# A change to a kernel

A Trainium2 kernel in Tile for eight cores. Each change is traced through the code before it is run; then its result is given, and at the end why.

## The inputs

From the reference program:

~~~python
D_MODEL = 2048
BATCH = 1
SEQ = 256
DEPTH = 1
HEAD_DIM = 128
A_HEADS = 8
DIL_PATTERNS = ((128, 1), (512, 4), (2048, 16))
B_Q_HEADS = 8
B_KV_HEADS = 2
GRID_W = 64
ROPE_THETA = 10000.0
Q_BLOCK = 128
NORM_EPS = 1e-6
PEER_HEADS = 8
PEER_N_KEYS = 128
PEER_N_EXPERTS = PEER_N_KEYS * PEER_N_KEYS
PEER_QUERY_DIM = 256
PEER_TOPK = 16
TOKEN_BLOCK = 128
A_WIDTH = A_HEADS * HEAD_DIM
B_Q_WIDTH = B_Q_HEADS * HEAD_DIM
B_KV_WIDTH = B_KV_HEADS * HEAD_DIM
MIX_WIDTH = A_WIDTH + B_Q_WIDTH
IN_COLS = 3 * A_WIDTH + B_Q_WIDTH + 2 * B_KV_WIDTH
kernel_name = "hybrid_dilated_gqa_peer_encoder"
_drawn_inputs = setup_float32
def setup_float32(seed: int = 0) -> dict:
    key = jax.random.key(0)
    ks = jax.random.split(key, 12)
    f32 = jnp.float32
    x = jax.random.normal(ks[0], (BATCH, SEQ, D_MODEL), f32)
    norm1_g = 1.0 + 0.02 * jax.random.normal(ks[1], (DEPTH, D_MODEL), f32)
    w_in = jax.random.normal(ks[2], (DEPTH, D_MODEL, IN_COLS), f32) * D_MODEL ** -0.5
    q_norm_g = 1.0 + 0.02 * jax.random.normal(ks[3], (DEPTH, HEAD_DIM), f32)
    k_norm_g = 1.0 + 0.02 * jax.random.normal(ks[4], (DEPTH, HEAD_DIM), f32)
    w_out = jax.random.normal(ks[5], (DEPTH, MIX_WIDTH, D_MODEL), f32) * MIX_WIDTH ** -0.5
    norm2_g = 1.0 + 0.02 * jax.random.normal(ks[6], (DEPTH, D_MODEL), f32)
    peer_w_query = jax.random.normal(ks[7], (DEPTH, D_MODEL, PEER_HEADS * PEER_QUERY_DIM), f32) * D_MODEL ** -0.5
    peer_sub_keys = jax.random.normal(ks[8], (DEPTH, PEER_HEADS, 2, PEER_N_KEYS, PEER_QUERY_DIM // 2), f32) * (PEER_QUERY_DIM // 2) ** -0.5
    peer_u = jax.random.normal(ks[9], (DEPTH, PEER_N_EXPERTS, D_MODEL), f32) * D_MODEL ** -0.5
    peer_v = jax.random.normal(ks[10], (DEPTH, PEER_N_EXPERTS, D_MODEL), f32) * PEER_HEADS ** -0.5
    final_norm_g = 1.0 + 0.02 * jax.random.normal(ks[11], (D_MODEL,), f32)
    return {"x": x, "norm1_g": norm1_g, "w_in": w_in, "q_norm_g": q_norm_g,
            "k_norm_g": k_norm_g, "w_out": w_out, "norm2_g": norm2_g,
            "peer_w_query": peer_w_query, "peer_sub_keys": peer_sub_keys,
            "peer_u": peer_u, "peer_v": peer_v, "final_norm_g": final_norm_g}
def setup_float32(seed=0):
    import zlib
    import numpy as np
    out = dict(_drawn_inputs(seed))
    spreads = {}
    factors = {'norm1_g': 3.409,
     'q_norm_g': 7.441,
     'k_norm_g': 8.0,
     'final_norm_g': 8.462,
     'norm2_g': 7.006}
    for name, (base, spread) in spreads.items():
        noise = np.random.default_rng([zlib.crc32(name.encode()), seed]).standard_normal(out[name].shape)
        drawn = base * np.exp(spread * noise) if base else spread * noise
        out[name] = __import__('jax').numpy.asarray(drawn.astype(out[name].dtype))
    for name, factor in factors.items():
        out[name] = (out[name] * factor).astype(out[name].dtype)
    return out
def setup_inputs():
    return {k: jnp.asarray(v).astype(jnp.bfloat16) for k, v in setup_float32(0).items()}
~~~

## The kernel

This version passes the check below. Parts that the changes do not touch are left out, as marked.

~~~python
import math
import ml_dtypes
import numpy as np
import concourse.bass as bass
from concourse import mybir
BF = mybir.dt.bfloat16
F32 = mybir.dt.float32
I32 = mybir.dt.int32
U32 = mybir.dt.uint32
FR = mybir.dt.float32r
A = mybir.AluOpType
AF = mybir.ActivationFunctionType
AX = mybir.AxisListType
G = [list(range(8))]
KB = 1024
EPS = 1e-6
SC = 128 ** -0.5
def input_shard_spec():
    return {
        "peer_u": (None, ("core_a", "core_b", "hbm"), None),
        "peer_v": (None, ("core_a", "core_b", "hbm"), None),
    }
def _consts():
    i = np.arange(128)
    ident = np.eye(128)
    iota = np.tile(i[None, :], (128, 1))
    mask = (i[:, None] // 8 == i[None, :] // 8).astype(np.float32)
    sel = [(i[None, :] == 2 * i[:, None] + j - 128 * h).astype(np.float32) for h in range(2) for j in range(2)]
    cb = np.concatenate([ident, iota, mask] + sel, axis=1).astype(ml_dtypes.bfloat16)
# ... lines 30 to 40 left out
    bias = np.stack([lm - 2.0 ** -(h + 1.0) * d for h in range(8)])
    bias = bias.reshape(8, 2, 128, 256).transpose(0, 2, 1, 3).reshape(8, 128, 512)
    bhi = bias.astype(ml_dtypes.bfloat16)
    bias = np.concatenate([bhi, (bias - bhi.astype(np.float64)).astype(ml_dtypes.bfloat16)], axis=2)
    codes = []
# ... lines 46 to 48 left out
    codes = np.tile(np.array(codes, dtype=np.int32)[None, :], (128, 1))
    return cb, rope, np.ascontiguousarray(bias), np.ascontiguousarray(codes)
SEG = ((0, 1, 16), (1, 2, 8), (2, 4, 5), (4, 8, 3), (8, 16, 1))
MAN = {mybir.EngineType.PE, mybir.EngineType.DVE, mybir.EngineType.Activation}
NC = sum((b - a) * n for a, b, n in SEG)
def exchange(tc, out, in_, stream=None, **kw):
    with tc.collective(replica_groups=G, shared_outs=[out], sems=1, stream=stream) as cc:
        (r,) = cc.sems
        n = cc.remote_dma_broadcast_einops(out, in_, remote_sem=r, **kw)
        cc.wait_inc(r, n, acquire=[out])
def kernel(tc, ins, outs):
# ... lines 60 to 67 left out
    with tc.sbuf_pool(name="big", bufs=1) as big, tc.sbuf_pool(name="sm", bufs=1) as sm, tc.psum_pool(name="ps", bufs=8) as pp:
        def ps(shape=(128, 512), dt=F32):
            return pp.tile(list(shape), dt, name="ps", tag="ps")
        def at(kb, shape, dt, name):
            return big.tile(list(shape), dt, name=name, offset=int(kb * KB))
        def st(shape, dt, name):
            return sm.tile(list(shape), dt, name=name)
        UT = [at(4 * i, [128, 8, 128, 2], BF, f"ut{i}") for i in range(16)]
# ... lines 76 to 92 left out
        bias = at(26, [128, 2, 2, 256], BF, "bias")
# ... lines 94 to 96 left out
        x1t = [at(168 + 4 * t, [128, 8, 2, 128], BF, f"x1t{t}") for t in range(2)]
        cb = st([128, 7, 128], BF, "cb")
        g1n = st([16, 128], BF, "g1n")
        g2c = st([128, 2], BF, "g2c")
        def dep(x, y, sync=True):
            c = mybir.DependencyClass.Sync if sync else mybir.DependencyClass.NoSync
            tc.add_manual_dep(x.ins, y.ins.name, mybir.DependencyInfo(c, mybir.DependencyReason.DATA), reason="order")
# ... lines 104 to 113 left out
        def load_w(w, c0):
            for h in range(4):
                nc.sync.dma_start(out=w[:, 4 * h:4 * h + 4], in_=wi[:, 4 * h:4 * h + 4, bass.ds(pid * 128 + c0, 128)])
# ... lines 117 to 123 left out
        load_w(wva, 2048)
        nc.sync.dma_start(out=bias[:], in_=bias_d[bass.ds(pid, 1)].rearrange("a p (h b c) -> (a p) h b c", h=2, b=2))
        for t in range(2):
            nc.sync.dma_start(out=xs[:, t], in_=ins["x"][0, 128 * t:128 * t + 128, bass.ds(pid * 256, 256)])
# ... lines 128 to 133 left out
        for q in range(8):
            nc.sync.dma_start(out=wq[:, q], in_=wqv[:, q, :, :, bass.ds(pid * 256, 256)])
        nc.sync.dma_start(out=cb[:, 1:7], in_=cbv[:, 1:7])
        def load_u(i, gate=None):
            u = at(64 + 4 * i, [128, 4, 512], BF, f"u{i}")
            ul = ins["peer_u"][0, 128 * i:128 * i + 128].rearrange("(c el) (a f) -> el a c f", el=32, a=4)
            for a in range(4):
                d = nc.sync.dma_start(out=u[32 * a:32 * a + 32], in_=ul[:, a])
                if gate is not None:
                    dep(d, gate)
            return u
        def trans_u(i, u):
            uu = u[:].rearrange("p c f -> p (c f)").bitcast(U32).rearrange("p (c b q i) -> p q c b i", c=4, b=2, q=8)
            nc.vector.transpose(out=UT[i][:].rearrange("p q e j -> p (q e j)").bitcast(U32).rearrange("p (q c e) -> p q c e", q=8, c=4), in_=uu)
        us = [load_u(i) for i in range(1)]
        idb = cb[:, 0]
        idf = st([128, 128], F32, "idf")
        ones = st([128, 128], F32, "ones")
# ... lines 152 to 160 left out
        wzs = st([128, 128], BF, "wzs")
        nc.gpsimd.memset(wzs[:], 0.0)
        def warm(n, src=None):
            p = ps()
            for _ in range(n):
                if src is None:
                    nc.tensor.matmul(p[:], lhsT=wz[:, 0:128], rhs=wz[:], start=True, stop=True)
                else:
                    nc.tensor.matmul(p[:, 0:256], lhsT=wzs[:], rhs=src, start=True, stop=True)
        def rstd_of(ms, name, w=2, eps=True):
            if eps:
                m = st([ms.shape[0], w], F32, name + "m")
                nc.gpsimd.tensor_scalar(out=m[:], in0=ms, scalar1=EPS, scalar2=None, op0=A.add)
                ms = m[:]
            r = st([ms.shape[0], w], F32, name)
            nc.gpsimd.tensor_tensor(out=r[:], in0=ms, in1=nhalf[0:ms.shape[0], 0:w], op=A.pow)
            return r
        def diag(col, name):
            dg = at(24, [128, 2, 128], F32, name + "d") if name == "r1b" else st([128, 2, 128], F32, name + "d")
            for t in range(2):
                nc.vector.tensor_scalar(out=dg[:, t], in0=idf[:], scalar1=col[:, t:t + 1], scalar2=None, op0=A.mult)
            return dg
        def rowcast(col, name, dg):
            p = ps()
            nc.tensor.matmul(p[:, 0:256], lhsT=ones[:], rhs=dg[:].rearrange("p t n -> p (t n)"), start=True, stop=True)
            r = at(42, [128, 256], F32, name) if name == "r1b" else st([128, 256], F32, name)
            nc.scalar.copy(out=r[:], in_=p[:, 0:256])
            return r
# ... lines 189 to 195 left out
        def pt_hi(p, w, n, k):
            for t in range(2):
                nc.tensor.matmul(p[t], lhsT=xhi[:, k, 128 * t:128 * t + 128], rhs=w[:, k], start=k == 0 and t == 0, stop=False, skip_group_check=True)
        def pt_lo(p, w, n, k):
            for t in range(2):
                nc.tensor.matmul(p[t], lhsT=xlo[:, k, 128 * t:128 * t + 128], rhs=w[:, k], start=False, stop=k == 15, skip_group_check=True)
# ... lines 202 to 240 left out
        def hd_pass(p, w, x, first, last):
            for k in range(16):
                nc.tensor.matmul(p[:, 0:256], lhsT=w[:, k], rhs=x[:, k], start=first and k == 0, stop=last and k == 15)
# ... lines 244 to 259 left out
        def rope_tr(i, ropd):
            p = ps()
            for t in range(2):
                nc.tensor.transpose(p[:, 128 * t:128 * t + 128], ropd[:, t], idf[:])
            qt = at(22 + i, [128, 256], FR, f"bT{i}")
            nc.scalar.copy(out=qt[:], in_=p[:, 0:256])
            qkT[i] = qt
        mixr = []
        mo_src = []
        def scores(s, qT, kT, bz):
            for t in range(2):
                if bz:
                    for h in range(2):
                        nc.tensor.matmul(s[t][:, 0:256], lhsT=idb, rhs=bias[:, h, t], start=h == 0, stop=False)
            for t in range(2):
                yield nc.tensor.matmul(s[t][:, 0:256], lhsT=qT[:, 128 * t:128 * t + 128], rhs=kT[:], start=not bz, stop=True)
        def softmax_a(s):
            mx = st([128, 2], F32, "mxB")
            pe = at(20, [128, 2, 256], BF, "peB")
            sm_ = st([128, 2], F32, "smB")
            for t in range(2):
                sv = s[t][:, 0:256]
                nc.vector.tensor_reduce(out=mx[:, t:t + 1], in_=sv, axis=AX.X, op=A.max, negate=True)
            for t in range(2):
                nc.scalar.activation(out=pe[:, t], in_=s[t][:, 0:256], func=AF.Exp, bias=mx[:, t:t + 1], scale=1.0, accum_out=sm_[:, t:t + 1])
            return pe, sm_
        def softmax_b(a, pe, sm_):
            rc = st([128, 2], F32, "rc" + "AB"[a])
            for t in range(2):
                nc.vector.reciprocal(out=rc[:, t:t + 1], in_=sm_[:, t:t + 1])
                nc.vector.tensor_scalar(out=pe[:, t], in0=pe[:, t], scalar1=rc[:, t:t + 1], scalar2=None, op0=A.mult)
        def tr_p(a, pe):
            p = ps((128, 2, 256), BF)
            for t in range(2):
                for kt in range(2):
                    nc.tensor.transpose(p[:, kt, 128 * t:128 * t + 128], pe[:, t, 128 * kt:128 * kt + 128], idb)
            pT = at(59, [128, 2, 256], BF, "pTA") if a == 0 else at(21, [128, 2, 256], BF, "pTB")
            nc.vector.tensor_copy(out=pT[:], in_=p[:])
            return pT
        def attend(a, pT, v):
            name = "AB"[a]
            o = ps()
            for kt in range(2):
                nc.tensor.matmul(o[:, 0:256], lhsT=v[:, kt], rhs=pT[:, kt], start=kt == 0, stop=kt == 1)
            mo = st([128, 256], BF, "mo" + name)
            g = nc.scalar.copy(out=mo[:], in_=o[:, 0:256])
            mo_src.append(mo[:])
            mr = at(128 + 4 * a, [128, 8, 256], BF, "mr" + name)
            exchange(tc, mr[:], mo[:], stream="m" + name, repeat="R p t -> S p R t")
            mixr.append((a, mr))
            return g
# ... lines 311 to 315 left out
        with tc.manual_schedule(engines=MAN):
# ... lines 317 to 343 left out
            sA = [ps(), ps()]
            scA = scores(sA, qaT, kaT, True)
            for k in range(8, 16):
                nc.tensor.matmul(pqa[:, 0:256], lhsT=wqa[:, k], rhs=xlo[:, k], start=False, stop=k == 15)
            nc.vector.tensor_tensor(out=qaT[:], in0=pqa[:, 0:256], in1=r1b[:], op=A.mult)
            pTB = tr_p(1, eB[0])
            for _ in scA:
# ... lines 351 to 355 left out
            for t in range(2):
                nc.vector.tensor_reduce(out=mxA[:, t:t + 1], in_=sA[t][:, 0:256], axis=AX.X, op=A.max, negate=True)
            for t in range(2):
                nc.scalar.activation(out=peA[t][:], in_=sA[t][:, 0:256], func=AF.Exp, bias=mxA[:, t:t + 1], scale=1.0, accum_out=smA[:, t:t + 1])
            gate1 = attend(1, pTB, vb)
            pva = ps()
            for t in range(2):
                for k in range(16):
                    nc.tensor.matmul(pva[:, 128 * t:128 * t + 128], lhsT=xhi[:, k, 128 * t:128 * t + 128], rhs=wva[:, k], start=k == 0, stop=k == 15)
            for t in range(2):
                nc.vector.reciprocal(out=rcA[:, t:t + 1], in_=smA[:, t:t + 1])
                nc.vector.tensor_scalar(out=peA[t][:], in0=peA[t][:], scalar1=rcA[:, t:t + 1], scalar2=None, op0=A.mult)
            for t in range(2):
                nc.scalar.activation(out=va[:, t], in_=pva[:, 128 * t:128 * t + 128], func=AF.Copy, scale=r1[:, t:t + 1])
            mrA = []
            for t in range(2):
# ... lines 372 to 379 left out
                mo = st([128, 128], BF, f"moA{t}")
                gate0 = nc.scalar.copy(out=mo[:], in_=o[:, 0:128])
                mr = at(128 + 2 * t, [128, 8, 128], BF, f"mrA{t}")
                exchange(tc, mr[:], mo[:], stream=f"mA{t}", repeat="R p t -> S p R t")
                mrA.append(mr)
        us += [load_u(i, gate0) for i in range(1, 3)]
        g2f = st([128, 2], F32, "g2f")
        nc.gpsimd.tensor_copy(out=g2f[:], in_=g2c[:])
        iotai = st([128, 128], I32, "iotai")
        nc.gpsimd.iota(iotai[:], pattern=[[1, 128]], base=0, channel_multiplier=0)
        msk = st([128, 3], I32, "msk")
        for c, v in enumerate((-128, -256, 127)):
            nc.gpsimd.iota(msk[:, c:c + 1], pattern=[[0, 1]], base=v, channel_multiplier=0)
        m15 = st([128, 2], I32, "m15")
        for c, v in enumerate((240, 15)):
            nc.gpsimd.iota(m15[:, c:c + 1], pattern=[[0, 1]], base=v, channel_multiplier=0)
        io16 = st([128, 2, 16], F32, "io16")
        for c, v in enumerate((16, 1)):
            nc.gpsimd.iota(io16[:, c], pattern=[[v, 16]], base=0, channel_multiplier=0, allow_small_or_imprecise_dtypes=True)
        codes = st([128, NC], I32, "codes")
        nc.sync.dma_start(out=codes[:], in_=codes_d[:])
        fgb = at(176, [128, 256], BF, "fgb")
        x1b = st([128, 2, 256], BF, "x1b")
        x1q = at(60, [128, 2, 256], BF, "x1q")
        hT = at(144, [128, 16, 256], BF, "hT")
        ohA = at(128, [128, 32, 128], BF, "ohA")
        ohB = at(152, [128, 32, 128], BF, "ohB")
        gr_ = [at(136 + 4 * h, [128, 8, 16, 16], BF, f"grr{h}") for h in range(2)]
        gsth = [at(160 + 4 * h, [128, 8, 16, 16], BF, f"gst{h}") for h in range(2)]
        hh = [at(28 + 4 * h, [128, 16, 128], BF, f"hh{h}") for h in range(2)]
        V = [None] * 16
        def trans(i):
            trans_u(i, us[i])
        x1s = at(177, [128, 8, 2, 256], BF, "x1s")
        NRAW = 4
        def mm(i, p, q0, q1):
            for q in range(q0, q1):
                for j in range(2):
                    if i >= NRAW:
                        nc.tensor.matmul(p[:, 0:256], lhsT=UT[i][:, q, :, j], rhs=x1s[:, q, j], start=(q == 0 and j == 0), stop=(q == 7 and j == 1))
                        continue
                    for t in range(2):
                        nc.tensor.matmul(p[:, 128 * t:128 * t + 128], lhsT=UT[i][:, q, :, j], rhs=x1t[t][:, q, j], start=(q == 0 and j == 0 and t == 0), stop=(q == 7 and j == 1), skip_group_check=True)
        def evac(i, p, r2b):
            if i < NRAW:
                a = sm.tile([128, 256], F32, name="act", bufs=2)
                nc.vector.tensor_tensor(out=a[:], in0=p[:, 0:256], in1=r2b[:], op=A.mult)
                nc.scalar.activation(out=hT[:, i], in_=a[:], func=AF.Gelu_apprx_tanh)
            else:
                nc.scalar.activation(out=hT[:, i], in_=p[:, 0:256], func=AF.Gelu_apprx_tanh)
        def chunk(i, r2b):
            p = ps()
            mm(i, p, 0, 8)
            evac(i, p, r2b)
        with tc.manual_schedule(engines=MAN):
            px = [[ps(), ps()], [ps(), ps()]]
            wos = wo[:].rearrange("p a R (m j) -> p a R j m", j=2)
            xsv = xs[:].rearrange("p t (m j) -> p t j m", j=2)
            mrB = mixr[0][1]
            for t in range(2):
                for j in range(2):
                    nc.tensor.matmul(px[t][j][:, 0:128], lhsT=xsv[:, t, j], rhs=idb, start=True, stop=False)
                    for R in range(8):
                        nc.tensor.matmul(px[t][j][:, 0:128], lhsT=wos[:, 1, R, j], rhs=mrB[:, R, 128 * t:128 * t + 128], start=False, stop=False)
            skp = ps((128, 2, 128), BF)
            skT = st([128, 2, 128], BF, "skT")
            for c in range(2):
                nc.tensor.transpose(skp[:, c], skn[:, c], idb)
            nc.scalar.copy(out=skT[:], in_=skp[:])
            trans(0)
            x1gs = [st([128, 2, 128], BF, f"x1g{t}") for t in range(2)]
            for t in range(2):
                for j in range(2):
                    for R in range(8):
                        nc.tensor.matmul(px[t][j][:, 0:128], lhsT=wos[:, 0, R, j], rhs=mrA[t][:, R], start=False, stop=R == 7)
                nc.vector.tensor_scalar(out=x1gs[t][:, 0], in0=px[t][0][:, 0:128], scalar1=g2f[:, 0:1], scalar2=None, op0=A.mult)
                gate = nc.scalar.activation(out=x1gs[t][:, 1], in_=px[t][1][:, 0:128], func=AF.Copy, scale=g2f[:, 1:2])
                exchange(tc, x1t[t][:], x1gs[t][:], stream=f"x1{t}", repeat="R (x i) j t -> S (R i) x j t", sizes=dict(i=16))
            for t in range(2):
                for j in range(2):
                    nc.scalar.activation(out=x1q[:, j, 128 * t:128 * t + 128], in_=px[t][j][:, 0:128], func=AF.Square, scale=2048 ** -0.5)
            p = ps()
            for t in range(2):
                for j in range(2):
                    nc.tensor.matmul(p[:, t:t + 1], lhsT=x1q[:, j, 128 * t:128 * t + 128], rhs=onb[:], start=j == 0, stop=j == 1)
            ss2p = st([128, 2], F32, "ss2p")
            nc.vector.tensor_scalar(out=ss2p[:], in0=p[:, 0:2], scalar1=EPS / 8, scalar2=None, op0=A.add)
            ss2r = st([128, 8, 2], F32, "ss2r")
            exchange(tc, ss2r[:], ss2p[:], stream="ss", repeat="R p t -> S p R t")
            for t in range(2):
                for j in range(2):
                    nc.vector.tensor_copy(out=x1b[:, j, 128 * t:128 * t + 128], in_=px[t][j][:, 0:128])
            x1r = st([128, 8, 2, 32], BF, "x1r")
            exchange(tc, x1r[:], x1b[:], stream="xr", rearrange="R m j (S t) -> S m R j t")
            us += [load_u(i, gate) for i in range(3, 16)]
            for i in range(1, 4):
                trans(i)
            ss2 = st([128, 2], F32, "ss2")
            nc.vector.tensor_reduce(out=ss2[:], in_=ss2r[:].rearrange("p R t -> p t R"), axis=AX.X, op=A.add)
            r2 = rstd_of(ss2[:], "r2", 2, False)
            x1c = st([128, 2, 32, 8], BF, "x1c")
            for j in range(2):
                nc.gpsimd.tensor_copy(out=x1c[:, j], in_=x1r[:, :, j].rearrange("p c t -> p t c"))
            qTb = at(132, [128, 2, 256], BF, "qTb")
            pq = [ps(), ps()]
            def query(c, t):
                sl = slice(128 * t, 128 * t + 128)
                for q in range(8):
                    for j in range(2):
                        nc.tensor.matmul(pq[c][:, sl], lhsT=wq[:, q, j, 128 * c:128 * c + 128], rhs=x1t[t][:, q, j], start=(q == 0 and j == 0), stop=(q == 7 and j == 1))
                if t == 1:
                    nc.scalar.copy(out=qTb[:, c], in_=pq[c][:, 0:256])
            query(0, 0)
            query(1, 0)
            query(0, 1)
            dg2 = diag(r2, "r2b")
            r2b = rowcast(r2, "r2b", dg2)
            trans(4)
            for q in range(0, 6, 2):
                for t in range(2):
                    nc.gpsimd.tensor_tensor(out=x1s[:, q:q + 2, :, 128 * t:128 * t + 128], in0=x1t[t][:, q:q + 2], in1=r2b[:, 128 * t:128 * t + 128].unsqueeze(1).unsqueeze(1).to_broadcast([128, 2, 2, 128]), op=A.mult)
            query(1, 1)
            trans(5)
            trans(6)
            for t in range(2):
                nc.vector.tensor_tensor(out=x1s[:, 6:8, :, 128 * t:128 * t + 128], in0=x1t[t][:, 6:8], in1=r2b[:, 128 * t:128 * t + 128].unsqueeze(1).unsqueeze(1).to_broadcast([128, 2, 2, 128]), op=A.mult)
            pc = [ps() for _ in range(4)]
            mm(0, pc[0], 0, 4)
            p = ps()
            for t in range(2):
                for c in range(2):
                    nc.tensor.matmul(p[:, 256 * t + 128 * c:256 * t + 128 * c + 128], lhsT=qTb[:, c, 128 * t:128 * t + 128], rhs=skT[:, c], start=True, stop=True)
            mm(0, pc[0], 4, 8)
            sc = at(128, [128, 2, 2, 128], F32, "sc")
            for t in range(2):
                nc.vector.tensor_scalar(out=sc[:, t].rearrange("p c n -> p (c n)"), in0=p[:, 256 * t:256 * t + 256], scalar1=r2[:, t:t + 1], scalar2=None, op0=A.mult)
            for i in range(1, 4):
                mm(i, pc[i], 0, 8)
            sci = sc[:].bitcast(I32).rearrange("p t c n -> p (t c) n")
            nc.vector.tensor_tensor(out=sci, in0=sci, in1=msk[:, 0:1].unsqueeze(2).to_broadcast([128, 4, 128]), op=A.bitwise_and)
            nc.vector.tensor_tensor(out=sci, in0=sci, in1=iotai[:].unsqueeze(1).to_broadcast([128, 4, 128]), op=A.bitwise_or)
            top = st([128, 2, 2, 16], F32, "top")
            scr = st([128, 4, 128], F32, "scr")
            tc4 = [(t, c) for t in range(2) for c in range(2)]
            for t, c in tc4:
                nc.vector.max(out=top[:, t, c, 0:8], in_=sc[:, t, c])
            evac(0, pc[0], r2b)
            for t, c in tc4:
                nc.vector.match_replace(out=scr[:, 2 * t + c], in_to_replace=top[:, t, c, 0:8], in_values=sc[:, t, c], imm_value=-3e38)
            for t, c in tc4:
                nc.vector.max(out=top[:, t, c, 8:16], in_=scr[:, 2 * t + c])
            evac(1, pc[1], r2b)
            idxi = st([128, 2, 2, 16], I32, "idxi")
            idx = st([128, 2, 2, 16], F32, "idx")
            cand = st([128, 2, NC], F32, "cand")
            o = 0
            for a0, a1, nq in SEG:
                na = a1 - a0
                nc.vector.tensor_tensor(
                    out=cand[:, :, o:o + na * nq].rearrange("p t (a b) -> p t a b", a=na),
                    in0=top[:, :, 0, a0:a1].unsqueeze(3).to_broadcast([128, 2, na, nq]),
                    in1=top[:, :, 1, 0:nq].unsqueeze(2).to_broadcast([128, 2, na, nq]), op=A.add)
                o += na * nq
            ci = cand[:].bitcast(I32)
            nc.vector.tensor_tensor(out=ci, in0=ci, in1=msk[:, 1:2].unsqueeze(2).to_broadcast([128, 2, NC]), op=A.bitwise_and)
            nc.vector.tensor_tensor(out=ci, in0=ci, in1=codes[:].unsqueeze(1).to_broadcast([128, 2, NC]), op=A.bitwise_or)
            evac(2, pc[2], r2b)
            best = st([128, 2, 16], F32, "best")
            for t in range(2):
                nc.vector.max(out=best[:, t, 0:8], in_=cand[:, t])
            nbm = st([128, 2], F32, "nbm")
            nc.vector.tensor_scalar(out=nbm[:], in0=best[:, :, 0], scalar1=-1.0, scalar2=None, op0=A.mult)
            for t in range(2):
                nc.vector.match_replace(out=scr[:, t, 0:NC], in_to_replace=best[:, t, 0:8], in_values=cand[:, t], imm_value=-3e38)
            for t in range(2):
                nc.vector.max(out=best[:, t, 8:16], in_=scr[:, t, 0:NC])
            nc.vector.tensor_tensor(out=idxi[:].rearrange("p t c n -> p (t c n)"), in0=top[:].bitcast(I32).rearrange("p t c n -> p (t c n)"), in1=msk[:, 2:3].to_broadcast([128, 64]), op=A.bitwise_and)
            nc.vector.tensor_copy(out=idx[:], in_=idxi[:])
            gz = st([128, 2], F32, "gz")
            ge = st([128, 2, 16], F32, "ge")
            nc.scalar.activation(out=gz[:, 0:1], in_=nhalf[:, 0:1], func=AF.Exp)
            for t in range(2):
                nc.scalar.activation(out=ge[:, t], in_=best[:, t], func=AF.Exp, bias=nbm[:, t:t + 1], scale=1.0, accum_out=gz[:, t:t + 1])
            for i in range(4, 6):
                chunk(i, r2b)
            pqi = st([128, 2, 2, 16], I32, "pqi")
            pqf = st([128, 2, 2, 16], F32, "pqf")
            for c in range(2):
                nc.vector.tensor_tensor(out=pqi[:, c], in0=best[:].bitcast(I32), in1=m15[:, c:c + 1].unsqueeze(2).to_broadcast([128, 2, 16]), op=A.bitwise_and)
            nc.vector.tensor_copy(out=pqf[:], in_=pqi[:])
            L = st([128, 2, 48], F32, "L")
            eq = at(130, [128, 2, 2, 16, 16], F32, "eq")
            for t, c in tc4:
                nc.vector.tensor_tensor(out=eq[:, c, t], in0=pqf[:, c, t].unsqueeze(2).to_broadcast([128, 16, 16]), in1=io16[:, c].unsqueeze(1).to_broadcast([128, 16, 16]), op=A.is_equal)
            evac(3, pc[3], r2b)
            for t, c in tc4:
                nc.vector.tensor_tensor(out=eq[:, c, t], in0=eq[:, c, t], in1=idx[:, t, c].unsqueeze(1).to_broadcast([128, 16, 16]), op=A.mult)
            gr = st([128, 2], F32, "gr")
            nc.vector.reciprocal(out=gr[:], in_=gz[:])
            for t in range(2):
                nc.vector.tensor_scalar(out=L[:, t, 32:48], in0=ge[:, t], scalar1=gr[:, t:t + 1], scalar2=None, op0=A.mult)
            for c in range(2):
                nc.vector.tensor_reduce(out=L[:, :, 16 * c:16 * c + 16], in_=eq[:, c], axis=AX.X, op=A.add)
            p6 = ps()
            mm(6, p6, 0, 8)
            p = ps()
            for t in range(2):
                nc.tensor.transpose(p[0:48, 128 * t:128 * t + 128], L[:, t], idf[:])
            LT = at(134, [48, 256], F32, "LT")
            gate2 = nc.scalar.copy(out=LT[:], in_=p[0:48, 0:256])
            evac(6, p6, r2b)
            Lr = st([128, 3, 32], F32, "Lr")
            exchange(tc, Lr[:], LT[:], stream="L", rearrange="R (a j) (S t) -> S (R j) a t", sizes=dict(a=3))
            for i in range(7, 10):
                trans(i)
                chunk(i, r2b)
            for i in range(16):
                V[i] = at(64 + 4 * i, [128, 2048], BF, f"v{i}")
            def load_v(i, h, g):
                d = nc.sync.dma_start(out=V[i][:, 1024 * h:1024 * h + 1024], in_=ins["peer_v"][0, 128 * i:128 * i + 128, 1024 * h:1024 * h + 1024])
                dep(d, g)
            nLr = st([128, 2, 32], F32, "nLr")
            nc.gpsimd.tensor_scalar(out=nLr[:], in0=Lr[:, 1:3], scalar1=-1.0, scalar2=None, op0=A.mult)
            for b in range(8):
                for k, t in enumerate(range(4 * b, 4 * b + 4)):
                    nc.vector.tensor_scalar(out=ohA[:, t], in0=cb[:, 1], scalar1=Lr[:, 0, t:t + 1], scalar2=None, op0=A.is_equal)
                    if k == 0:
                        ab = sm.tile([128, 128], BF, name="ab", bufs=2)
                        nc.scalar.activation(out=ab[:], in_=cb[:, 1], func=AF.Abs, bias=nLr[:, 0, t:t + 1])
                        nc.scalar.activation(out=ohB[:, t], in_=ab[:], func=AF.Relu, bias=Lr[:, 2, t:t + 1], scale=nLr[:, 1, t:t + 1])
                    else:
                        e = nc.vector if k == 2 else nc.gpsimd
                        e.tensor_scalar(out=ohB[:, t], in0=cb[:, 1], scalar1=Lr[:, 1, t:t + 1], scalar2=Lr[:, 2, t:t + 1], op0=A.is_equal, op1=A.mult)
                if b % 2 == 1:
                    trans(9 + b // 2 + 1)
            for b in range(8):
                if b in (2, 4, 6):
                    chunk(9 + b // 2, r2b)
                p = ps((128, 4, 128))
                for t in range(4):
                    nc.tensor.matmul(p[:, t], lhsT=ohB[:, 4 * b + t], rhs=ohA[:, 4 * b + t], start=True, stop=True)
                gate3 = nc.scalar.copy(out=gsth[b // 4][:].rearrange("p s i t -> p t s i")[:, 4 * (b % 4):4 * (b % 4) + 4], in_=p[:].rearrange("p t (s i) -> p t s i", s=8))
                if b % 4 == 3:
                    exchange(tc, gr_[b // 4][:], gsth[b // 4][:], stream=f"G{b // 4}", rearrange="R p S i t -> S p R i t")
            for i in range(14, 16):
                trans(i)
            for i in range(13, 16):
                chunk(i, r2b)
            for i in range(16):
                load_v(i, 0, gate2)
            nc.sync.dma_start(out=fgb[:], in_=ins["final_norm_g"][:].rearrange("(c f) -> c f", c=8).partition_broadcast(16))
            for i in range(16):
                load_v(i, 1, gate3)
            T = (16, 8, 8)
            T0 = (0, 16, 24)
            part0 = [at(20 + 2 * g, [128, 8, 16, 8], BF, f"part0{g}") for g in range(2)]
# ... lines 636 to 639 left out
            mkf = at(36, [128, 128], F32, "mkf")
            nc.vector.tensor_copy(out=mkf[:], in_=cb[:, 2])
            yss = st([128, 3], F32, "yss")
            yr = [at(4 * h, [8 * T[h], 8, 256], BF, f"yr{h}") for h in range(3)]
            def hmul(h):
                for i in range(16):
                    o = hh[h][:, i]
                    o = o.rearrange("p (R t) -> p R t", R=8) if h == 0 else o.rearrange("p (a R t) -> p R a t", a=2, R=8)
                    a0, a1 = hT[:, i].rearrange("p (R t) -> p R t", R=8)[:, :, 16 * h:16 * h + 16], gr_[h][:, :, i]
                    if h:
                        a0, a1 = a0.rearrange("p R (a t) -> p R a t", a=2), a1.rearrange("p R (a t) -> p R a t", a=2)
                    nc.vector.tensor_tensor(out=o, in0=a0, in1=a1, op=A.mult)
            po0 = [part0[g][:].rearrange("p s t c -> p c (s t)") for g in range(2)]
            po3 = [part12[g][:].rearrange("p a s t c -> p c (a s t)") for g in range(2)]
# ... lines 654 to 665 left out
            def send(h, g):
                src = part0[g][:] if h == 0 else part[h][g]
                exchange(tc, pr[h][g][:], src, stream=f"p{g}", rearrange="R p S t c -> S p R t c")
            def ysum(h, g):
                yo = y[h][0:8 * T[h], 128 * g:128 * g + 128]
                for j in range(2):
                    nc.tensor.matmul(yo, lhsT=x1c[:, j, T0[h]:T0[h] + T[h]].rearrange("p t c -> p (t c)"), rhs=cb[:, 3 + 2 * g + j], start=j == 0, stop=False)
                for R in range(8):
                    nc.tensor.matmul(yo, lhsT=pr[h][g][:, R].rearrange("p t c -> p (t c)"), rhs=idb, start=False, stop=R == 7)
            def fin1(h):
                n = 8 * T[h]
                ysq = at(37 + h, [128, 256], F32, f"ysq{h}")
                nc.scalar.activation(out=ysq[0:n], in_=y[h][0:n, 0:256], func=AF.Square, scale=2048 ** -0.5, accum_out=yss[0:n, h:h + 1])
            def fin2(h):
                n = 8 * T[h]
                p = ps()
                nc.tensor.matmul(p[0:n, 0:1], lhsT=mkf[0:n, 0:n], rhs=yss[0:n, h:h + 1], start=True, stop=True)
                yt = st([n, 1], F32, f"yt{h}")
                nc.vector.tensor_scalar(out=yt[:], in0=p[0:n, 0:1], scalar1=EPS, scalar2=None, op0=A.add)
                r3 = rstd_of(yt[:], f"r3{h}", 1, False)
                yo = at(40 + 0.5 * h, [n, 256], BF, f"yo{h}")
                nc.vector.scalar_tensor_tensor(out=yo[:], in0=y[h][0:n, 0:256], scalar=r3[:, 0:1], in1=fgb[0:n], op0=A.mult, op1=A.mult)
                exchange(tc, yr[h][:], yo[:], stream="y", repeat="R p f -> S p R f")
# ... lines 689 to 728 left out
~~~

## The check

Each version is built for the chip and then run in the instruction-level simulator with its race detector on. The run must end, and the outputs must be finite and agree with the reference within bounds. A version can fail by a data race, a semaphore race, a deadlock, NaN or inf, wrong values, a read of memory that it has not written, or a refusal by the build. The simulator fills memory that was never written with NaN and refuses most reads of bytes that still belong to an earlier tile. Tile gives a tile its slot at its first write; tiles of one tag take their slots in the order in which the code first writes them, while other ready work may be reordered; a deadlock over slots is found when the kernel is built.

## Change 1, to the kernel above

~~~diff
--- before.py
+++ after.py
@@ -145,7 +145,7 @@
         def trans_u(i, u):
             uu = u[:].rearrange("p c f -> p (c f)").bitcast(U32).rearrange("p (c b q i) -> p q c b i", c=4, b=2, q=8)
             nc.vector.transpose(out=UT[i][:].rearrange("p q e j -> p (q e j)").bitcast(U32).rearrange("p (q c e) -> p q c e", q=8, c=4), in_=uu)
-        us = [load_u(i) for i in range(1)]
+        us = [load_u(0)]
         idb = cb[:, 0]
         idf = st([128, 128], F32, "idf")
         ones = st([128, 128], F32, "ones")
@@ -358,6 +358,7 @@
             for t in range(2):
                 nc.scalar.activation(out=peA[t][:], in_=sA[t][:, 0:256], func=AF.Exp, bias=mxA[:, t:t + 1], scale=1.0, accum_out=smA[:, t:t + 1])
             gate1 = attend(1, pTB, vb)
+            us += [load_u(1, gate1)]
             pva = ps()
             for t in range(2):
                 for k in range(16):
@@ -382,7 +383,7 @@
                 mr = at(128 + 2 * t, [128, 8, 128], BF, f"mrA{t}")
                 exchange(tc, mr[:], mo[:], stream=f"mA{t}", repeat="R p t -> S p R t")
                 mrA.append(mr)
-        us += [load_u(i, gate0) for i in range(1, 3)]
+        us += [load_u(2, gate0)]
         g2f = st([128, 2], F32, "g2f")
         nc.gpsimd.tensor_copy(out=g2f[:], in_=g2c[:])
         iotai = st([128, 128], I32, "iotai")
@@ -393,17 +394,18 @@
         m15 = st([128, 2], I32, "m15")
         for c, v in enumerate((240, 15)):
             nc.gpsimd.iota(m15[:, c:c + 1], pattern=[[0, 1]], base=v, channel_multiplier=0)
-        io16 = st([128, 2, 16], F32, "io16")
+        iok = st([128, 2, 16, 16], BF, "iok")
         for c, v in enumerate((16, 1)):
-            nc.gpsimd.iota(io16[:, c], pattern=[[v, 16]], base=0, channel_multiplier=0, allow_small_or_imprecise_dtypes=True)
+            nc.gpsimd.iota(iok[:, c], pattern=[[v, 16], [0, 16]], base=0, channel_multiplier=0, allow_small_or_imprecise_dtypes=True)
         codes = st([128, NC], I32, "codes")
         nc.sync.dma_start(out=codes[:], in_=codes_d[:])
         fgb = at(176, [128, 256], BF, "fgb")
         x1b = st([128, 2, 256], BF, "x1b")
         x1q = at(60, [128, 2, 256], BF, "x1q")
         hT = at(144, [128, 16, 256], BF, "hT")
-        ohA = at(128, [128, 32, 128], BF, "ohA")
-        ohB = at(152, [128, 32, 128], BF, "ohB")
+        ohA = at(128, [128, 4, 128, 8], BF, "ohA")
+        ohB = at(152, [128, 4, 128, 8], BF, "ohB")
+        io8 = at(52, [128, 128, 8], BF, "io8")
         gr_ = [at(136 + 4 * h, [128, 8, 16, 16], BF, f"grr{h}") for h in range(2)]
         gsth = [at(160 + 4 * h, [128, 8, 16, 16], BF, f"gst{h}") for h in range(2)]
         hh = [at(28 + 4 * h, [128, 16, 128], BF, f"hh{h}") for h in range(2)]
@@ -446,7 +448,9 @@
             for c in range(2):
                 nc.tensor.transpose(skp[:, c], skn[:, c], idb)
             nc.scalar.copy(out=skT[:], in_=skp[:])
+            nc.scalar.copy(out=io8[:], in_=cb[:, 1].unsqueeze(2).to_broadcast([128, 128, 8]))
             trans(0)
+            trans(1)
             x1gs = [st([128, 2, 128], BF, f"x1g{t}") for t in range(2)]
             for t in range(2):
                 for j in range(2):
@@ -458,6 +462,7 @@
             for t in range(2):
                 for j in range(2):
                     nc.scalar.activation(out=x1q[:, j, 128 * t:128 * t + 128], in_=px[t][j][:, 0:128], func=AF.Square, scale=2048 ** -0.5)
+            trans(2)
             p = ps()
             for t in range(2):
                 for j in range(2):
@@ -468,18 +473,13 @@
             exchange(tc, ss2r[:], ss2p[:], stream="ss", repeat="R p t -> S p R t")
             for t in range(2):
                 for j in range(2):
-                    nc.vector.tensor_copy(out=x1b[:, j, 128 * t:128 * t + 128], in_=px[t][j][:, 0:128])
+                    nc.scalar.copy(out=x1b[:, j, 128 * t:128 * t + 128], in_=px[t][j][:, 0:128])
             x1r = st([128, 8, 2, 32], BF, "x1r")
             exchange(tc, x1r[:], x1b[:], stream="xr", rearrange="R m j (S t) -> S m R j t")
-            us += [load_u(i, gate) for i in range(3, 16)]
-            for i in range(1, 4):
-                trans(i)
+            us += [load_u(i, gate) for i in range(3, 12)]
             ss2 = st([128, 2], F32, "ss2")
             nc.vector.tensor_reduce(out=ss2[:], in_=ss2r[:].rearrange("p R t -> p t R"), axis=AX.X, op=A.add)
             r2 = rstd_of(ss2[:], "r2", 2, False)
-            x1c = st([128, 2, 32, 8], BF, "x1c")
-            for j in range(2):
-                nc.gpsimd.tensor_copy(out=x1c[:, j], in_=x1r[:, :, j].rearrange("p c t -> p t c"))
             qTb = at(132, [128, 2, 256], BF, "qTb")
             pq = [ps(), ps()]
             def query(c, t):
@@ -492,45 +492,44 @@
             query(0, 0)
             query(1, 0)
             query(0, 1)
+            query(1, 1)
             dg2 = diag(r2, "r2b")
+            pc = [ps() for _ in range(4)]
+            mm(0, pc[0], 0, 3)
+            p = ps()
+            for t in range(2):
+                for c in range(2):
+                    nc.tensor.matmul(p[:, 256 * t + 128 * c:256 * t + 128 * c + 128], lhsT=qTb[:, c, 128 * t:128 * t + 128], rhs=skT[:, c], start=True, stop=True)
+            sci = at(128, [128, 4, 128], I32, "sc")
+            sc = sci[:].bitcast(F32)
             r2b = rowcast(r2, "r2b", dg2)
-            trans(4)
-            for q in range(0, 6, 2):
+            for q in range(0, 8, 2):
                 for t in range(2):
                     nc.gpsimd.tensor_tensor(out=x1s[:, q:q + 2, :, 128 * t:128 * t + 128], in0=x1t[t][:, q:q + 2], in1=r2b[:, 128 * t:128 * t + 128].unsqueeze(1).unsqueeze(1).to_broadcast([128, 2, 2, 128]), op=A.mult)
-            query(1, 1)
-            trans(5)
-            trans(6)
-            for t in range(2):
-                nc.vector.tensor_tensor(out=x1s[:, 6:8, :, 128 * t:128 * t + 128], in0=x1t[t][:, 6:8], in1=r2b[:, 128 * t:128 * t + 128].unsqueeze(1).unsqueeze(1).to_broadcast([128, 2, 2, 128]), op=A.mult)
-            pc = [ps() for _ in range(4)]
-            mm(0, pc[0], 0, 4)
-            p = ps()
-            for t in range(2):
-                for c in range(2):
-                    nc.tensor.matmul(p[:, 256 * t + 128 * c:256 * t + 128 * c + 128], lhsT=qTb[:, c, 128 * t:128 * t + 128], rhs=skT[:, c], start=True, stop=True)
-            mm(0, pc[0], 4, 8)
-            sc = at(128, [128, 2, 2, 128], F32, "sc")
-            for t in range(2):
-                nc.vector.tensor_scalar(out=sc[:, t].rearrange("p c n -> p (c n)"), in0=p[:, 256 * t:256 * t + 256], scalar1=r2[:, t:t + 1], scalar2=None, op0=A.mult)
-            for i in range(1, 4):
+            x1c = st([128, 2, 32, 8], BF, "x1c")
+            for j in range(2):
+                nc.gpsimd.tensor_copy(out=x1c[:, j], in_=x1r[:, :, j].rearrange("p c t -> p t c"))
+            nc.vector.scalar_tensor_tensor(out=sci[:], in0=p[:].bitcast(I32).rearrange("p (a n) -> p a n", a=4), scalar=msk[:, 0:1], in1=iotai[:].unsqueeze(1).to_broadcast([128, 4, 128]), op0=A.bitwise_and, op1=A.bitwise_or)
+            mm(0, pc[0], 3, 8)
+            for i in range(1, 3):
                 mm(i, pc[i], 0, 8)
-            sci = sc[:].bitcast(I32).rearrange("p t c n -> p (t c) n")
-            nc.vector.tensor_tensor(out=sci, in0=sci, in1=msk[:, 0:1].unsqueeze(2).to_broadcast([128, 4, 128]), op=A.bitwise_and)
-            nc.vector.tensor_tensor(out=sci, in0=sci, in1=iotai[:].unsqueeze(1).to_broadcast([128, 4, 128]), op=A.bitwise_or)
             top = st([128, 2, 2, 16], F32, "top")
             scr = st([128, 4, 128], F32, "scr")
             tc4 = [(t, c) for t in range(2) for c in range(2)]
             for t, c in tc4:
-                nc.vector.max(out=top[:, t, c, 0:8], in_=sc[:, t, c])
-            evac(0, pc[0], r2b)
+                nc.vector.max(out=top[:, t, c, 0:8], in_=sc[:, 2 * t + c])
+            trans(3)
+            mm(3, pc[3], 0, 8)
             for t, c in tc4:
-                nc.vector.match_replace(out=scr[:, 2 * t + c], in_to_replace=top[:, t, c, 0:8], in_values=sc[:, t, c], imm_value=-3e38)
+                nc.vector.match_replace(out=scr[:, 2 * t + c], in_to_replace=top[:, t, c, 0:8], in_values=sc[:, 2 * t + c], imm_value=-3e38)
             for t, c in tc4:
                 nc.vector.max(out=top[:, t, c, 8:16], in_=scr[:, 2 * t + c])
-            evac(1, pc[1], r2b)
+            evac(0, pc[0], r2b)
             idxi = st([128, 2, 2, 16], I32, "idxi")
-            idx = st([128, 2, 2, 16], F32, "idx")
+            nc.vector.tensor_tensor(out=idxi[:].rearrange("p t c n -> p (t c n)"), in0=top[:].bitcast(I32).rearrange("p t c n -> p (t c n)"), in1=msk[:, 2:3].to_broadcast([128, 64]), op=A.bitwise_and)
+            idr = at(54, [128, 2, 2, 16, 16], BF, "idr")
+            for c in range(2):
+                nc.scalar.copy(out=idr[:, c], in_=idxi[:, :, c].unsqueeze(3).to_broadcast([128, 2, 16, 16]))
             cand = st([128, 2, NC], F32, "cand")
             o = 0
             for a0, a1, nq in SEG:
@@ -541,95 +540,120 @@
                     in1=top[:, :, 1, 0:nq].unsqueeze(2).to_broadcast([128, 2, na, nq]), op=A.add)
                 o += na * nq
             ci = cand[:].bitcast(I32)
-            nc.vector.tensor_tensor(out=ci, in0=ci, in1=msk[:, 1:2].unsqueeze(2).to_broadcast([128, 2, NC]), op=A.bitwise_and)
-            nc.vector.tensor_tensor(out=ci, in0=ci, in1=codes[:].unsqueeze(1).to_broadcast([128, 2, NC]), op=A.bitwise_or)
-            evac(2, pc[2], r2b)
+            nc.vector.scalar_tensor_tensor(out=ci, in0=ci, scalar=msk[:, 1:2], in1=codes[:].unsqueeze(1).to_broadcast([128, 2, NC]), op0=A.bitwise_and, op1=A.bitwise_or)
+            evac(1, pc[1], r2b)
+            trans(4)
             best = st([128, 2, 16], F32, "best")
             for t in range(2):
                 nc.vector.max(out=best[:, t, 0:8], in_=cand[:, t])
             nbm = st([128, 2], F32, "nbm")
-            nc.vector.tensor_scalar(out=nbm[:], in0=best[:, :, 0], scalar1=-1.0, scalar2=None, op0=A.mult)
+            nc.vector.scalar_tensor_tensor(out=nbm[:], in0=best[:, :, 0], scalar=-1.0, in1=r2[:], op0=A.mult, op1=A.mult)
             for t in range(2):
                 nc.vector.match_replace(out=scr[:, t, 0:NC], in_to_replace=best[:, t, 0:8], in_values=cand[:, t], imm_value=-3e38)
             for t in range(2):
                 nc.vector.max(out=best[:, t, 8:16], in_=scr[:, t, 0:NC])
-            nc.vector.tensor_tensor(out=idxi[:].rearrange("p t c n -> p (t c n)"), in0=top[:].bitcast(I32).rearrange("p t c n -> p (t c n)"), in1=msk[:, 2:3].to_broadcast([128, 64]), op=A.bitwise_and)
-            nc.vector.tensor_copy(out=idx[:], in_=idxi[:])
+            evac(2, pc[2], r2b)
             gz = st([128, 2], F32, "gz")
             ge = st([128, 2, 16], F32, "ge")
             nc.scalar.activation(out=gz[:, 0:1], in_=nhalf[:, 0:1], func=AF.Exp)
             for t in range(2):
-                nc.scalar.activation(out=ge[:, t], in_=best[:, t], func=AF.Exp, bias=nbm[:, t:t + 1], scale=1.0, accum_out=gz[:, t:t + 1])
-            for i in range(4, 6):
-                chunk(i, r2b)
+                nc.scalar.activation(out=ge[:, t], in_=best[:, t], func=AF.Exp, bias=nbm[:, t:t + 1], scale=r2[:, t:t + 1], accum_out=gz[:, t:t + 1])
             pqi = st([128, 2, 2, 16], I32, "pqi")
-            pqf = st([128, 2, 2, 16], F32, "pqf")
+            pqf = st([128, 2, 2, 16], BF, "pqf")
             for c in range(2):
                 nc.vector.tensor_tensor(out=pqi[:, c], in0=best[:].bitcast(I32), in1=m15[:, c:c + 1].unsqueeze(2).to_broadcast([128, 2, 16]), op=A.bitwise_and)
             nc.vector.tensor_copy(out=pqf[:], in_=pqi[:])
             L = st([128, 2, 48], F32, "L")
-            eq = at(130, [128, 2, 2, 16, 16], F32, "eq")
-            for t, c in tc4:
-                nc.vector.tensor_tensor(out=eq[:, c, t], in0=pqf[:, c, t].unsqueeze(2).to_broadcast([128, 16, 16]), in1=io16[:, c].unsqueeze(1).to_broadcast([128, 16, 16]), op=A.is_equal)
+            eq = at(130, [128, 2, 2, 16, 16], BF, "eq")
+            trans(5)
+            for c in range(2):
+                nc.vector.tensor_tensor(out=eq[:, c], in0=pqf[:, c].unsqueeze(2).to_broadcast([128, 2, 16, 16]), in1=iok[:, c].unsqueeze(1).to_broadcast([128, 2, 16, 16]), op=A.is_equal)
+            eqf = eq[:].rearrange("p c t a k -> p (c t a k)")
+            nc.vector.tensor_tensor(out=eqf, in0=eqf, in1=idr[:].rearrange("p c t a k -> p (c t a k)"), op=A.mult)
             evac(3, pc[3], r2b)
-            for t, c in tc4:
-                nc.vector.tensor_tensor(out=eq[:, c, t], in0=eq[:, c, t], in1=idx[:, t, c].unsqueeze(1).to_broadcast([128, 16, 16]), op=A.mult)
+            eq4 = eq[:].rearrange("p c t a k -> p (c t) (a k)")
+            for w in (128, 64, 32):
+                nc.vector.tensor_tensor(out=eq4[:, :, 0:w], in0=eq4[:, :, 0:w], in1=eq4[:, :, w:2 * w], op=A.add)
+            nc.vector.tensor_tensor(out=L[:].rearrange("p t (a k) -> p a t k", a=3)[:, 0:2], in0=eq[:, :, :, 0], in1=eq[:, :, :, 1], op=A.add)
             gr = st([128, 2], F32, "gr")
             nc.vector.reciprocal(out=gr[:], in_=gz[:])
             for t in range(2):
                 nc.vector.tensor_scalar(out=L[:, t, 32:48], in0=ge[:, t], scalar1=gr[:, t:t + 1], scalar2=None, op0=A.mult)
-            for c in range(2):
-                nc.vector.tensor_reduce(out=L[:, :, 16 * c:16 * c + 16], in_=eq[:, c], axis=AX.X, op=A.add)
-            p6 = ps()
-            mm(6, p6, 0, 8)
+            trans(6)
+            trans(7)
+            chunk(4, r2b)
+            p5 = ps()
+            mm(5, p5, 0, 4)
             p = ps()
             for t in range(2):
                 nc.tensor.transpose(p[0:48, 128 * t:128 * t + 128], L[:, t], idf[:])
             LT = at(134, [48, 256], F32, "LT")
             gate2 = nc.scalar.copy(out=LT[:], in_=p[0:48, 0:256])
-            evac(6, p6, r2b)
+            mm(5, p5, 4, 8)
+            evac(5, p5, r2b)
             Lr = st([128, 3, 32], F32, "Lr")
             exchange(tc, Lr[:], LT[:], stream="L", rearrange="R (a j) (S t) -> S (R j) a t", sizes=dict(a=3))
-            for i in range(7, 10):
-                trans(i)
-                chunk(i, r2b)
+            us += [load_u(i, gate2) for i in range(12, 16)]
+            chunk(6, r2b)
             for i in range(16):
                 V[i] = at(64 + 4 * i, [128, 2048], BF, f"v{i}")
             def load_v(i, h, g):
                 d = nc.sync.dma_start(out=V[i][:, 1024 * h:1024 * h + 1024], in_=ins["peer_v"][0, 128 * i:128 * i + 128, 1024 * h:1024 * h + 1024])
-                dep(d, g)
+                if g is not None:
+                    dep(d, g)
             nLr = st([128, 2, 32], F32, "nLr")
             nc.gpsimd.tensor_scalar(out=nLr[:], in0=Lr[:, 1:3], scalar1=-1.0, scalar2=None, op0=A.mult)
-            for b in range(8):
-                for k, t in enumerate(range(4 * b, 4 * b + 4)):
-                    nc.vector.tensor_scalar(out=ohA[:, t], in0=cb[:, 1], scalar1=Lr[:, 0, t:t + 1], scalar2=None, op0=A.is_equal)
-                    if k == 0:
+            Lb = st([128, 3, 32], BF, "Lb")
+            nc.vector.tensor_copy(out=Lb[:], in_=Lr[:])
+            def onehots(b):
+                sl = slice(8 * b, 8 * b + 8)
+                nc.vector.tensor_tensor(out=ohA[:, b], in0=io8[:], in1=Lb[:, 0, sl].unsqueeze(1).to_broadcast([128, 128, 8]), op=A.is_equal)
+                nc.vector.tensor_tensor(out=ohB[:, b, :, 4:8], in0=io8[:, :, 4:8], in1=Lb[:, 1, 8 * b + 4:8 * b + 8].unsqueeze(1).to_broadcast([128, 128, 4]), op=A.is_equal)
+                nc.vector.tensor_tensor(out=ohB[:, b, :, 4:8], in0=ohB[:, b, :, 4:8], in1=Lb[:, 2, 8 * b + 4:8 * b + 8].unsqueeze(1).to_broadcast([128, 128, 4]), op=A.mult)
+                for k in range(4):
+                    t = 8 * b + k
+                    if k < 2:
                         ab = sm.tile([128, 128], BF, name="ab", bufs=2)
                         nc.scalar.activation(out=ab[:], in_=cb[:, 1], func=AF.Abs, bias=nLr[:, 0, t:t + 1])
-                        nc.scalar.activation(out=ohB[:, t], in_=ab[:], func=AF.Relu, bias=Lr[:, 2, t:t + 1], scale=nLr[:, 1, t:t + 1])
+                        nc.scalar.activation(out=ohB[:, b, :, k], in_=ab[:], func=AF.Relu, bias=Lr[:, 2, t:t + 1], scale=nLr[:, 1, t:t + 1])
                     else:
-                        e = nc.vector if k == 2 else nc.gpsimd
-                        e.tensor_scalar(out=ohB[:, t], in0=cb[:, 1], scalar1=Lr[:, 1, t:t + 1], scalar2=Lr[:, 2, t:t + 1], op0=A.is_equal, op1=A.mult)
-                if b % 2 == 1:
-                    trans(9 + b // 2 + 1)
-            for b in range(8):
-                if b in (2, 4, 6):
-                    chunk(9 + b // 2, r2b)
-                p = ps((128, 4, 128))
-                for t in range(4):
-                    nc.tensor.matmul(p[:, t], lhsT=ohB[:, 4 * b + t], rhs=ohA[:, 4 * b + t], start=True, stop=True)
-                gate3 = nc.scalar.copy(out=gsth[b // 4][:].rearrange("p s i t -> p t s i")[:, 4 * (b % 4):4 * (b % 4) + 4], in_=p[:].rearrange("p t (s i) -> p t s i", s=8))
-                if b % 4 == 3:
-                    exchange(tc, gr_[b // 4][:], gsth[b // 4][:], stream=f"G{b // 4}", rearrange="R p S i t -> S p R i t")
-            for i in range(14, 16):
+                        nc.gpsimd.tensor_scalar(out=ohB[:, b, :, k], in0=cb[:, 1], scalar1=Lr[:, 1, t:t + 1], scalar2=Lr[:, 2, t:t + 1], op0=A.is_equal, op1=A.mult)
+            def gmm(b):
+                for u in range(2):
+                    p = ps((128, 4, 128))
+                    for t in range(4):
+                        nc.tensor.matmul(p[:, t], lhsT=ohB[:, b, :, 4 * u + t], rhs=ohA[:, b, :, 4 * u + t], start=True, stop=True)
+                    t0 = 8 * (b % 2) + 4 * u
+                    nc.scalar.copy(out=gsth[b // 2][:].rearrange("p s i t -> p t s i")[:, t0:t0 + 4], in_=p[:].rearrange("p t (s i) -> p t s i", s=8))
+                if b % 2:
+                    exchange(tc, gr_[b // 2][:], gsth[b // 2][:], stream=f"G{b // 2}", rearrange="R p S i t -> S p R i t")
+            onehots(0)
+            trans(8)
+            chunk(7, r2b)
+            onehots(1)
+            trans(9)
+            chunk(8, r2b)
+            gmm(0)
+            onehots(2)
+            trans(10)
+            chunk(9, r2b)
+            gmm(1)
+            onehots(3)
+            trans(11)
+            chunk(10, r2b)
+            gmm(2)
+            trans(12)
+            chunk(11, r2b)
+            gmm(3)
+            for i in range(13, 16):
                 trans(i)
-            for i in range(13, 16):
+            for i in range(12, 16):
                 chunk(i, r2b)
             for i in range(16):
-                load_v(i, 0, gate2)
+                load_v(i, 0, None)
             nc.sync.dma_start(out=fgb[:], in_=ins["final_norm_g"][:].rearrange("(c f) -> c f", c=8).partition_broadcast(16))
             for i in range(16):
-                load_v(i, 1, gate3)
+                load_v(i, 1, None)
             T = (16, 8, 8)
             T0 = (0, 16, 24)
             part0 = [at(20 + 2 * g, [128, 8, 16, 8], BF, f"part0{g}") for g in range(2)]
~~~

### Trace

1. The diff, in order.
- `us = [load_u(0)]`: same call. `load_u(1, gate1)` moves into the schedule that holds `attend(1, pTB, vb)`, and `load_u(2, gate0)` stays behind it (u1 at 68 KB, u2 at 72 KB).
- `io16` becomes `iok`, bf16 [128,2,16,16].
- `ohA`/`ohB` become [128,4,128,8] at 128 and 152 KB; `io8` is new at 52 KB.
- ACT fills `io8`; `trans(1)` and `trans(2)` move earlier; the `x1b` copies move from DVE to ACT.
- `load_u(3..11)` keep `gate`; 12 to 15 take `gate2`.
- `query(1,1)`, `pc`, the scores and `rowcast` are reordered; all of `x1s` goes to GpSimd, and `x1c`, already there, moves behind it.
- Masking becomes `scalar_tensor_tensor` on unscaled scores; `r2` enters at `nbm` and the Exp.
- `idr` is new at 54 KB; `eq` becomes bf16; a tree of adds replaces the reduce.
- `Lb`, `onehots`, `gmm` and a new chunk order; `load_v` loses both gates.

2. `gate1`. `attend` ends with `return g`, the ACT copy into `mo`, so the name is bound before `load_u(1, gate1)`. `dep(d, gate)` makes the DMA wait on that copy, and the copy needs nothing from u1. `trans(1)` then has its source.

3. `io8` and `idr` by bytes. `io8` is 128*8*2 = 2048 B, 52 to 54 KB. `idr` is 2*2*16*16*2 = 2048 B, 54 to 56 KB. Both lie under UT[13] (52 to 56 KB). Does `trans(13)` overwrite them too early? The last `io8` read is DVE's in `onehots(3)`; `trans(13)` follows on DVE, which is manually ordered, and `idr` was read much earlier by the `eqf` product. UT[13] gets its slot at that first write, so the overlap is in order. Earlier tenants of 52 KB are in left-out lines.

4. Do `trans(1)` and `trans(2)`, now ahead of `x1gs` and `ss2p`, form a cycle? They wait on their u loads (`gate1`, `gate0`, both in the schedule before this one). PE's `px` matmuls and the ACT Squares do not need these DVE instructions.

5. PSUM, tag `ps`, 8 slots. First writes: px00, px01, px10, px11, skp, p(ss), pq0, pq1, pc0, scores, rowcast, pc1, pc2, pc3, chunk 4, p5, pLT. The ninth, pc0, needs one of the eight back: skp is freed by its ACT copy and p(ss) by `ss2p`, and the last readers of the four px tiles are the ACT `x1b` copies, which stand before the `qTb` copies in ACT order and wait on nothing later. There are enough slots: pc0, scores, rowcast, pc1, pc2 and pc3 can take the six of px, skp and p(ss), chunk 4 and p5 those of pq0 and pq1 (the `qTb` copies), and pLT that of pc0, freed by `evac(0)`. No ring of waits appears.

6. pc0 is split 0 to 3 and 3 to 8 around other matmuls. Only q=0, j=0, t=0 carries start, so the other column half finds clear bits and overwrites, then both accumulate. The Trainium skill's PSUM page bounds a start's clearing to its own bank and quadrants; scores and rowcast are other tiles in other banks. The four score groups share a bank but each completes before the next start, and clearing does not touch data.

7. `scalar_tensor_tensor(out=sci, in0=p.bitcast(I32), scalar=msk[:,0:1], in1=iotai)`. One tensor input is PSUM, the other SBUF. In raw-bit mode a 4-byte pointer scalar passes as raw bits, as the Trainium skill's DVE scalar-operand page says. Shapes are [128,4,128] throughout; column 256t+128c is row 2t+c, matching `sc[:, 2 * t + c]`. r2 is positive, so order is unchanged. The weights are exp(r2*best - r2*best0): same softmax. `nbm` takes stride 32 from `best` and [128,2] from `r2`, which is legal.

8. `eq`. With value index a and slot k, `iok[c,a,k]` = 16a or a, `pqf` broadcasts over a, and `idr[c,t,a,k]` = idx[t,c,a]. First term 0, middle 128, last 240: exact in bf16. At most one a is nonzero per slot, so bf16 adds are exact up to 127. Widths: 256 to 128, to 64, to 32; what remains is a=0 and a=1, and the final add writes L at 48t+16c+k. That is the old layout.

9. Order around `idr`: DVE issues `evac(0)`, then `idxi`; ACT issues gelu(0), then the `idr` copies; the DVE product waits on ACT. ACT's prior work needs only earlier DVE work. No cycle. `eq` occupies 130 to 132 KB beside `qTb` at 132 and LT at 134.

10. One-hots. `ohA` is 8192 B, 128 to 136 KB, over `sc`, `eq`, `qTb` and LT, all spent once L is exchanged; `Lb` waits on that. For each b of four, k=0,1 is ACT, 2,3 GpSimd, 4 to 7 DVE: all eight slots are written. `gmm` b=0 fills tokens 0 to 7, b=1 8 to 15, then b=2 starts the second half: 32 tokens. Bf16 weights were already rounded to bf16 in `ohB`. Matmul operands step 16 B, which costs speed only.

11. Chunks: 4, 5, 6, then 7 to 11, then 12 to 15; each `trans(i)` precedes its chunk in code. `x1s` is filled q=0,2,4,6 in pairs by GpSimd from SBUF only. hT[0..15] are all written.

12. Removed gates. V[i] sits on u[i] (64+4i KB). Can V[12] take 112 KB before u12, which now waits on `gate2`? Then u12 would need V[12] freed, V[12] is read after the chunks, and `trans(12)` needs u12: a slot cycle. In code the V writes stand after every `load_u`. SP is outside `MAN`, so the manual schedule does not pin its order. Against the cycle: the loads of u precede in code and the V writes are lowest of that group, and overlapping fixed addresses are handed on after the earlier tile's reads. The lines do not settle whether an idle SP may overtake. It stays an open risk.

13. Small-pool growth: `iok` adds 896 B over `io16`, `Lb` 192, while `idx` and half of `pqf` leave 384: about 700 B; the total is left out. `gate3` loses its name; its printed uses go with it, while left-out lines cannot be checked.

14. Weighing: values, PSUM slots and engine order close. The riskiest new access is the ungated V load over u12 to u15, a possible build deadlock if SP is reordered; the code order `us += [load_u(i, gate2) ...]` before `load_v` speaks for its closing. The forecast is a pass, with that deadlock as the main alternative.

Verdict before the run: it passes the check (chance of passing: 62 in 100).

### Result

The version passed the check.

## Why change 1 passed

A near version read memory that it had not written, or went out of bounds:

~~~text
concourse.bass_interp.WorkerFailure: Worker process crashed during simulation: 1 (exit code 1), 2 (exit code 1), 3 (exit code 1), 4 (exit code 1), 5 (exit code 1), 6 (exit code 1), 7 (exit code 1), 8 (exit code 1)
Worker 1 raised RuntimeError: Attempt to read data for sbuf tensor ut3_113 (id: 9) accessed memory that's uninitialized
(The other workers' errors are in this exception's `raised`, and on stderr.)
~~~

From that version to this one:

~~~diff
--- before.py
+++ after.py
@@ -512,5 +512,5 @@
             nc.vector.scalar_tensor_tensor(out=sci[:], in0=p[:].bitcast(I32).rearrange("p (a n) -> p a n", a=4), scalar=msk[:, 0:1], in1=iotai[:].unsqueeze(1).to_broadcast([128, 4, 128]), op0=A.bitwise_and, op1=A.bitwise_or)
             mm(0, pc[0], 3, 8)
-            for i in range(1, 4):
+            for i in range(1, 3):
                 mm(i, pc[i], 0, 8)
             top = st([128, 2, 2, 16], F32, "top")
@@ -520,4 +520,5 @@
                 nc.vector.max(out=top[:, t, c, 0:8], in_=sc[:, 2 * t + c])
             trans(3)
+            mm(3, pc[3], 0, 8)
             for t, c in tc4:
                 nc.vector.match_replace(out=scr[:, 2 * t + c], in_to_replace=top[:, t, c, 0:8], in_values=sc[:, 2 * t + c], imm_value=-3e38)
~~~

The place where the near version broke is the moved transpose of chunk 3. The old kernel ran `for i in range(1, 4): trans(i)` well before the first `mm`. The change puts `trans(1)` and `trans(2)` early, but moves `trans(3)` to between the first `nc.vector.max` loop and the `match_replace` loop. `mm(3, ...)` reads `UT[3]` as `lhsT=UT[i][:, q, :, j]`.

This version stops the first loop at `for i in range(1, 3)` and writes `mm(3, pc[3], 0, 8)` directly after `trans(3)`. The matmul's read is therefore traced after the DVE write of `UT[3]`, and the dependency between the two engines follows from that order.

The near version kept `for i in range(1, 4)` before `trans(3)`. There the read of `UT[3]` comes first in the code, when nothing has written the tile. The message names that tile: `sbuf tensor ut3_113` "accessed memory that's uninitialized". The only lines that differ are the loop bound and the moved `mm(3, ...)`.

The rule, from the code and the message: by itself Tile orders a read only behind writes that precede it in the code, and a read with none before it meets bytes that its tile has not yet written. The other chunks, 4 to 15, also have `trans(i)` before `chunk(i, r2b)` or, for 5, before `mm(5, p5, 0, 4)`.

On a chip. No chip run of this version is shown, and a pass in the simulator leaves that open.

The trace in hindsight. The forecast was right, but the deciding place got no direct test: step 11 checks "Chunks: 4, 5, 6, then 7 to 11, then 12 to 15" and leaves out 0 to 3, where `mm(3, ...)` moved behind `trans(3)`. Step 4 treats `trans(1)` and `trans(2)` only for a cycle.

Step 12 left a slot cycle over u12 and V[12] as an open risk. In the code u12 is first written by `load_u(i, gate2)`, before any V write. The build's success settles that no deadlock arose. Step 7 is false where it says that `nbm` "takes stride 32 from `best`": `best` is [128, 2, 16], so `best[:, :, 0]` steps 16 elements, or 64 B; nothing else in the step depends on that number. Step 13's "about 700 B" recounts as 896 + 192 - 384 = 704. Steps 3 and 13 rested partly on left-out lines.

To carry over. When a change moves some of a loop's producers later, pair each index's consumer with its producer in code order, here every `mm(i, ...)` with its `trans(i)`, including the indices of the first, unrolled chunks.
